# A change to a kernel

A Trainium2 kernel in raw Bass. Each change is traced through the code before it is run; then its result is given, and at the end why.

## The inputs

From the reference program:

~~~python
D_MODEL = 1024
BATCH = 1
SEQ = 1024
DEPTH = 2
QBLOCK = 128
WINDOW = 128
EPS = 1e-6
ROPE_THETA = 10000.0
MLA_HEADS = D_MODEL // 128
MLA_Q_RANK = D_MODEL // 4
MLA_KV_RANK = D_MODEL // 8
MLA_NOPE = 64
MLA_ROPE = 32
MLA_V = 64
SWA_HEADS = D_MODEL // 128
SWA_KV_HEADS = SWA_HEADS // 4
SWA_HEAD_DIM = 64
FOX_HEADS = D_MODEL // 64
FOX_HEAD_DIM = 64
FOX_WIDTH = FOX_HEADS * FOX_HEAD_DIM
FORGET_BIAS_INIT = 2.0
EVEN_WIDTH = MLA_HEADS * MLA_V + SWA_HEADS * SWA_HEAD_DIM
EVEN_SPLITS = (MLA_Q_RANK, MLA_KV_RANK, MLA_ROPE, SWA_HEADS * SWA_HEAD_DIM,
               SWA_KV_HEADS * SWA_HEAD_DIM, SWA_KV_HEADS * SWA_HEAD_DIM, EVEN_WIDTH)
ODD_SPLITS = (FOX_WIDTH, FOX_WIDTH, FOX_WIDTH, FOX_HEADS, FOX_WIDTH)
N_EVEN = (DEPTH + 1) // 2
N_ODD = DEPTH // 2
DEPTH_2 = 1
MIX_WIDTH = D_MODEL
MLSTM_WIDTH = D_MODEL // 2
MLSTM_HEADS = 4
MLSTM_HEAD_DIM = MLSTM_WIDTH // MLSTM_HEADS
CHUNK = 64
CONV_WIDTH = 4
POOL_WIDTH = MIX_WIDTH - MLSTM_WIDTH
MEM_LEN = 256
def setup_inputs(seed=0):
    out = dict(first_inputs(seed))
    for name, value in second_inputs(seed + 1).items():
        if name != "x":
            out[name + "_2"] = value
    return out
def setup_inputs(seed=0):
    import zlib
    import numpy as np
    out = dict(_drawn_inputs(seed))
    spreads = {}
    factors = {'e_g_in': 3.056,
     'e_g_q_a': 8.0,
     'e_g_kv_a': 8.0,
     'e_sinks': 36.514,
     'b_i_2': 64.0,
     'head_norm_g_2': 4.912,
     'router_bias_2': 2.912,
     'ln_moe_b_2': 2.853,
     'o_g_in': 8.0,
     'o_b_f': 5.364,
     'pool_scale_2': 3.677}
    for name, (base, spread) in spreads.items():
        noise = np.random.default_rng([zlib.crc32(name.encode()), seed]).standard_normal(out[name].shape)
        drawn = base * np.exp(spread * noise) if base else spread * noise
        out[name] = __import__('jax').numpy.asarray(drawn.astype(out[name].dtype))
    for name, factor in factors.items():
        out[name] = (out[name] * factor).astype(out[name].dtype)
    return out
~~~

## The kernel

This version passes the check below. Parts that the changes do not touch are left out, as marked.

~~~python
from contextlib import ExitStack
import concourse.bass as bass
from concourse import mybir
F32 = mybir.dt.float32
BF16 = mybir.dt.bfloat16
I32 = mybir.dt.int32
U32 = mybir.dt.uint32
ALU = mybir.AluOpType
ACT = mybir.ActivationFunctionType
AXX = mybir.AxisListType.X
MUL, ADD, SUB, MAX, MIN = ALU.mult, ALU.add, ALU.subtract, ALU.max, ALU.min
S = 1024
D = 1024
NT = 8
# ... lines 15 to 36 left out
C_TI = 896
# ... lines 38 to 42 left out
KW = 256
class Event:
    def __init__(self, sem, base=0):
        self.sem, self.base, self.n = sem, base, 0
    def block(self, n):
        at = self.n
        self.n += n
        return at
    def again(self, n=0):
        at = self.block(n)
        return Event(self.sem, self.base + at)
class Waits:
# ... lines 55 to 60 left out
    def wait_ge(self, event, value):
        if value > self.seen.get(id(event), 0):
            self.eng.wait_ge(event.sem, event.base + value)
            self.seen[id(event)] = value
class Chain:
    def __init__(self, eng, sem):
        self.eng, self.sem, self.n = eng, sem, 0
# ... lines 68 to 72 left out
def program(nc, x, positions, e_g_in, e_w_in, e_g_q_a, e_w_q_up, e_g_kv_a, e_w_kv_up, e_sinks, e_w_out,
# ... lines 74 to 78 left out
    with ctx:
        def event(name):
            return Event(ctx.enter_context(nc.semaphore(name)))
        vec, act, pe, pool, sync = nc.vector, nc.scalar, nc.tensor, nc.gpsimd, nc.sync
        A = ctx.enter_context(nc.sbuf_tensor("arena", [128, 52920], F32))
# ... lines 84 to 87 left out
        PUT = ctx.enter_context(nc.sbuf_tensor("places", [128, 32], I32))
        stacks = ctx.enter_context(nc.sbuf_tensor("stacks", [128, 52], F32))
        STACK, STACK2 = stacks[:, 0:16], stacks[:, 16:52]
        FLG = ctx.enter_context(nc.sbuf_tensor("flag", [128, 1], I32))
        posi = ctx.enter_context(nc.sbuf_tensor("posi", [128, 8], I32))
        x1 = nc.dram_tensor("x1_scratch", (S, D), F32).ap()
        x2 = nc.dram_tensor("x2_scratch", (S, D), F32).ap()
# ... lines 95 to 100 stand in the diff
            a = top[0]
            top[0] += int(words)
            assert top[0] <= 52920, top[0]
            return A[:, a:a + int(words)]
        HT = area(32 * KW).rearrange("p (k s) -> p k s", k=8)
        OT = area(32 * KW).rearrange("p (k s) -> p k s", k=8)
        WR = [area(16 * KW) for _ in range(4)]
        X0 = top[0]
        XB = [area(4 * KW) for _ in range(3)]
        SCR = area(60 * KW)
        CST = area(C_N)
# ... lines 112 to 114 left out
        def scr(kb, words):
            return SCR[:, int(kb * KW):int(kb * KW) + words]
        def bank(b, n=1):
            return PS[:, 512 * b:512 * (b + n)]
        def cols(buf, t):
            return buf[:, :, 128 * t:128 * t + 128]
        def tiled(buf, k):
            return buf.rearrange("p (k c) -> p k c", k=k)
# ... lines 123 to 167 left out
        V = Waits(vec)
        C = Waits(act)
        P = Waits(pe)
        G = Waits(pool)
        Y = Waits(sync)
# ... lines 173 to 176 left out
        xn_done, x_turned = event("tile_normed"), event("tile_turned")
        ht_a, ht_v = event("turned_out_by_act"), event("turned_out_by_dve")
        proj_done, res_done = event("projected"), event("added")
        d_x = [event(f"x_landed_{i}") for i in range(3)]
        d_sx = [event(f"x_stored_{i}") for i in range(3)]
        d_sn = [event(f"normed_stored_{i}") for i in range(2)]
# ... lines 183 to 193 left out
        def load(dst, src, event):
            sync.dma_start(dst, src, allow_slow_non_contiguous=True).then_inc(event.sem, 16)
# ... lines 196 to 217 left out
        for e in (sq_done, eps_done, pow_done, xn_done, ht_a, ht_v):
# ... lines 219 to 223 left out
        def sp_entry():
            wi = e_w_in[0]
            load(XB[0], x[0][0:128, :], d_x[0])
            load(GN, row(e_g_in[0]), d_ge)
# ... lines 228 to 236 left out
            for t in range(3, NT):
                Y.wait_ge(xn_done, t - 2)
# ... lines 239 to 311 left out
        def pe_entry():
            P.wait_ge(d_c, 16)
            for i in range(NT + 2):
                if i == 1:
                    P.wait_ge(const_done, 3)
                if i < NT:
                    P.wait_ge(xn_done, i + 1)
# ... lines 319 to 339 left out
        def act_entry_squares(t):
            C.wait_ge(d_x[t % 3], 16 * (t // 3 + 1))
            C.wait_ge(x_turned, 2 * t - 2)
            act.activation(XN[t % 2], XB[t % 3], ACT.Square, scale=1.0 / 32.0,
                           accum_out=ent[t % 3][:, 0:1]).then_inc(sq_done.sem, 1)
        def act_entry():
            act_entry_squares(0)
            act_entry_squares(1)
            for i in range(NT + 2):
                if i >= 2:
# ... lines 350 to 354 left out
                    act.activation(cn[:, 256:384], lb[:, 256:384], ACT.Square, scale=128.0 ** -0.5,
                                   accum_out=s[:, 1:2]).then_inc(lat_sq.sem, 1)
                if i < NT:
                    C.wait_ge(x_turned, 2 * i + 1)
                    act.activation(HT[:, 0:4, 128 * i:128 * i + 128], tiled(bank(4), 4), ACT.Copy).then_inc(ht_a.sem, 1)
# ... lines 360 to 366 left out
        def dve_entry_norm(t):
            V.wait_ge(pow_done, t + 1)
            vec.scalar_tensor_tensor(XN[t % 2], XB[t % 3], ent[t % 3][:, 2:3], GN, MUL, MUL).then_inc(xn_done.sem, 1)
# ... lines 370 to 461 left out
        def act_queries():
            meet(C, entry_over)
            for i in range(NT + 1):
# ... lines 465 to 467 left out
                if i < NT:
# ... lines 469 to 473 left out
                    act.activation(VM[:, i, :], gb, ACT.Copy, scale=0.5).then_inc(v_out.sem, 1)
                if i >= 1:
                    t = i - 1
                    C.wait_ge(q_turned, 2 * t + 1)
                    act.activation(QT8[0:96, 0:4, 128 * t:128 * t + 128], tiled(bank(4)[0:96, :], 4),
                                   ACT.Copy).then_inc(qt_a.sem, 1)
# ... lines 480 to 510 left out
        class Pairs:
# ... lines 512 to 544 left out
            def turned(self, eng, key):
# ... lines 546 to 596 left out
        def act_pairs(st, exponentials, filler):
            for s in range(st.n + 1):
                if s < st.n:
                    exponentials(s)
                if s >= 1:
                    for dst, src in turned_out(st, C, s - 1, 0):
                        act.activation(dst, src, ACT.Copy).then_inc(pt_a.sem, 1)
                filler(s)
                if s >= 1:
                    for dst, src in turned_out(st, C, s - 1, 1):
                        act.activation(dst, src, ACT.Copy).then_inc(pt_a.sem, 1)
                    if s % 4 == 0 and st.by_act(("o", s // 4 - 1)):
                        st.turned(C, ("o", s // 4 - 1))
                        C.wait_ge(og_done, st.og + s // 4 - 1)
                        act.activation(st.GRT, bank(5), ACT.Copy).then_inc(pt_a.sem, 1)
# ... lines 612 to 643 left out
        def act_gate(src, u, free):
            C.wait_ge(gate_done, free)
            act.activation(GE[u % 2][:, 0:128], src, ACT.Tanh, scale=0.5).then_inc(f_a.sem, 1)
# ... lines 647 to 740 left out
        def act_mla_exponentials(s):
            n, a8 = 128 * (s % 8 + 1), at8[s % 6]
            for h in range(2):
# ... lines 744 to 747 left out
                act.activation(mla.weights(s, h)[:, 0:n], bank(2 * h, 2)[:, 0:n], ACT.Exp, bias=a8[:, h:h + 1],
                               accum_out=a8[:, 2 + h:3 + h]).then_inc(ex_done.sem, 1)
# ... lines 750 to 815 left out
        def act_swa_unit(unit, b):
# ... lines 817 to 824 left out
            elif kind == "v":
                act.activation(VS[:, j, :], bank(b)[:, 0:128], ACT.Copy, scale=0.5).then_inc(f_a.sem, 1)
# ... lines 827 to 902 left out
        def act_swa():
# ... lines 904 to 906 left out
            for s in range(32 + 3):
                if s < 32:
# ... lines 909 to 911 left out
                    for h in range(2):
                        act.activation(sw3[:, h, lo:256], sw3[:, h, lo:256], ACT.Exp, bias=a8[:, h:h + 1],
                                       accum_out=a8[:, 4 + h:5 + h])
# ... lines 915 to 1017 left out
        def act_out_squares(st, i, stored):
# ... lines 1019 to 1022 left out
            act.activation(XN[i % 2], XB[i % 3], ACT.Square, scale=1.0 / 32.0,
                           accum_out=ent[i % 3][:, 0:1]).then_inc(sq_done.sem, 1)
# ... lines 1025 to 1038 left out
        class PairStep:
# ... lines 1040 to 1055 left out
            def rows(self, t, k):
                return OT[:, 4 * k:4 * k + 4, 128 * t:128 * t + 128]
            def bank(self, p, i):
                return bank((7 * (p - self.first) + i) % 4)
# ... lines 1060 to 1092 left out
        def pe_out_pairs(st, names, before, more=None, ahead=None, late={}, begun=0, behind=None, turned=None):
# ... lines 1094 to 1132 left out
        def act_pairs_rms(st, before, stored, made=0, ahead=None):
# ... lines 1134 to 1150 left out
        def act_pairs_ln(st, before, xb, ahead=None, between=None, behind=None):
# ... lines 1152 to 1201 left out
        def dve_pairs_rms(st, names, before, xb, gains, made=0):
# ... lines 1203 to 1241 left out
        def pool_pairs(st, names, before, xb, root_of, last=None):
# ... lines 1243 to 1335 left out
        NLK = tiled(XB[2][:, 0:128], 8)
# ... lines 1337 to 1467 left out
        def pe_fox_unit(unit, ks=range(8)):
# ... lines 1469 to 1476 left out
        def act_fox_unit(unit):
# ... lines 1478 to 1480 left out
            act.activation((QF, KF)[j][0][:, 512 * n:512 * n + 512], fox_bank(unit), ACT.Copy,
                           scale=(0.125, 1.0)[j]).then_inc(ring_a.sem, 1)
# ... lines 1483 to 1688 left out
        def act_fox_scores(u, blocks):
            p, g = u // 2, u % 2
            for b, h in blocks:
                if b < 4 * g:
# ... lines 1693 to 1695 left out
                    act.activation(sx(g, h, b, 0)[:, 0, :], fox_bank(("s", u, b, h)), ACT.Identity,
                                   bias=NLK[:, b, 2 * p + h:2 * p + h + 1]).then_inc(ring_a.sem, 1)
# ... lines 1698 to 1914 left out
            def bank(self, key):
                i = self.of[key][0]
                if self.first is not None:
                    return bank(self.first if i == 0 else 6 + (i - 1) % 2)
                return bank(6 + i % 2)
# ... lines 1920 to 1950 left out
        PSC = stats(4)
# ... lines 1952 to 2065 left out
        def act_mix_tanh(h, w):
            C.wait_ge(conv_done, 2 * h + w + 1)
            C.wait_ge(silu_done, 2 * h + w)
            act.activation(EX, CV[h % 2][w], ACT.Tanh, scale=0.5).then_inc(conv_exp.sem, 1)
        def act_mix_qk(h, w, n):
# ... lines 2071 to 2073 left out
            act.activation(zb[:, 3 + 512 * n:515 + 512 * n], mix.bank(("qk"[w], h, n)), ACT.Copy).then_inc(f_a.sem, 1)
        def act_mix_vo(h, t):
# ... lines 2076 to 2080 left out
            act.activation(VO[h % 2][:, t, 130:258], zb[:, 128:256], ACT.Tanh, scale=0.5).then_inc(f_a.sem, 1)
# ... lines 2082 to 2154 left out
        def act_mix_gates_1():
# ... lines 2156 to 2160 left out
            act.activation(EXg, EXg, ACT.Ln, bias=1.0).then_inc(gate_act.sem, 1)
# ... lines 2162 to 2282 left out
        def act_mix_turned(i):
            h, t = i // 8, i % 8
            C.wait_ge(hn_turned, i + 1)
            act.activation(OT[:, h, 128 * t:128 * t + 128], bank(4)[:, 0:128], ACT.Copy).then_inc(hn_out.sem, 1)
        def act_mixer():
# ... lines 2288 to 2305 left out
            for s in range(32 + 1):
                if s < 32:
                    h, t = s // 8, s % 8
                    C.wait_ge(em_mask, s + 1)
                    act.activation(EM[s % 4], EM[s % 4], ACT.Exp, bias=GC[:, t, h:h + 1]).then_inc(em_exp.sem, 1)
# ... lines 2311 to 2417 left out
        def act_pools(s):
            for piece in POOLS.get(s, ()):
                if piece[0] == "u":
# ... lines 2421 to 2426 left out
                    act.activation(UP[1 - g % 2][:, 512 * n:512 * n + 512], mix.bank(piece), ACT.Copy).then_inc(f_a.sem, 1)
                else:
                    g = piece[1]
                    C.wait_ge(z_done, 24)
                    for n in range(2):
                        mix.made(C, ("pm", g, n))
                        act.activation(OT[:, 4 + g, 512 * n:512 * n + 512], mix.bank(("pm", g, n)), ACT.Identity,
                                       scale=PSC[:, g:g + 1]).then_inc(f_a.sem, 1)
# ... lines 2435 to 2455 left out
        lnst = [stats(18) for _ in range(3)]
# ... lines 2457 to 2464 left out
        def sp_out_ln(st, src, *dst, late=None):
            for t in range(NT):
                if t == NT - 1 and late is not None:
                    late()
                Y.wait_ge(xn_done, st.xn + t + 1)
                for d in dst:
                    sync.dma_start(d[128 * t:128 * t + 128, :], XN[t % 2]).then_inc(d_sn[t % 2].sem, 16)
                if t + 3 < NT:
                    load_tile(src, t + 3, st)
        def dve_layer_norm(st, t, gains, stored, per):
# ... lines 2475 to 2477 left out
            if t >= 2:
                V.wait_ge(d_sn[t % 2], stored[t % 2] + per * (t // 2))
# ... lines 2480 to 2482 left out
            if t == NT - 1:
                vec.scalar_tensor_tensor(xn[:, 0:512], xn[:, 0:512], s[:, 15:16], BN_L[:, 0:512], MUL,
                                         ADD).then_inc(xn_half.sem, 1)
                vec.scalar_tensor_tensor(xn[:, 512:1024], xn[:, 512:1024], s[:, 15:16], BN_L[:, 512:1024], MUL,
                                         ADD).then_inc(xn_done.sem, 1)
            else:
                vec.scalar_tensor_tensor(xn, xn, s[:, 15:16], BN_L, MUL, ADD).then_inc(xn_done.sem, 1)
        def dve_pairs_ln(st, names, before, gains, stored, per=16):
            meet(V, before)
            for name in names:
                landed(V, name)
            dve_pair_right(st)
            for p in range(4):
                dve_pair(st, p, 1)
                dve_pair(st, p, 2)
                if p:
                    dve_turned(st, 2 * p - 2)
                dve_pair(st, p, 3)
                if p:
                    dve_turned(st, 2 * p - 1)
                dve_pair(st, p, 4)
                V.wait_ge(res_done, st.res + 2 * p + 1)
                dve_layer_stats(lnst[2 * p % 3], XB[2 * p % 3])
                dve_layer_norm(st, 2 * p, gains, stored, per)
                dve_pair(st, p, 5)
                dve_pair(st, p, 6)
                V.wait_ge(res_done, st.res + 2 * p + 2)
                dve_layer_stats(lnst[(2 * p + 1) % 3], XB[(2 * p + 1) % 3])
                dve_layer_norm(st, 2 * p + 1, gains, stored, per)
            dve_turned(st, 7)
# ... lines 2513 to 2555 left out
        cross_over = over(ox_a, ox_v, px_a, px_v, xo_done, xv_done, px_turned)
# ... lines 2557 to 2590 left out
        def act_cross_quad(n):
            C.wait_ge(qx_made, 7 * n + 1)
            act.activation(cross_places(n)[0], bank(7 * n % 4), ACT.Copy, scale=1.0 / 16.0).then_inc(qx_first.sem, 1)
# ... lines 2594 to 2661 left out
        def pe_cross():
# ... lines 2663 to 2679 left out
            for s in range(NT + 2):
# ... lines 2681 to 2688 left out
                for c in CROSS_VALUES.get(s, ())[:2]:
# ... lines 2690 to 2696 left out
                for c in CROSS_VALUES.get(s, ())[2:]:
# ... lines 2698 to 2710 left out
        def act_cross_values(g, c):
            if c % 2 == 0:
                C.wait_ge(xv_done, 8 * g + c + 1)
                act.activation(OT[:, c, 512 * g:512 * g + 512], bank(6), ACT.Copy).then_inc(ox_a.sem, 1)
# ... lines 2715 to 2718 left out
        def act_cross_memory():
            for t in range(2):
                for half in range(2):
                    C.wait_ge(mem_turned, 2 * t + half + 1)
                    act.activation(MT[:, 4 * half:4 * half + 4, 128 * t:128 * t + 128], tiled(bank(4 + half), 4),
                                   ACT.Copy).then_inc(mem_a.sem, 1)
        def act_cross_keys(j, c):
            xu.made(C, ("k", j, c))
            act.activation(KX[:, 4 * j + c, :], xu.bank(("k", j, c))[:, 0:256], ACT.Copy).then_inc(f_a.sem, 1)
# ... lines 2728 to 2731 left out
        def act_cross():
# ... lines 2733 to 2739 left out
            for s in range(NT + 2):
                for c in CROSS_VALUES.get(s, ())[:2]:
                    act_cross_values(*c)
                if 1 <= s <= NT:
                    t = s - 1
                    C.wait_ge(px_turned, 2 * t + 1)
                    act.activation(HT[:, 0:4, 128 * t:128 * t + 128], tiled(bank(4), 4), ACT.Copy).then_inc(px_a.sem, 1)
                if s < NT:
# ... lines 2748 to 2750 left out
                    for h in range(4):
                        m = act.activation(PX[s % 2][:, 256 * h:256 * h + 256], sc[:, 256 * h:256 * h + 256], ACT.Exp,
                                           bias=e[:, h:h + 1], accum_out=e[:, 4 + h:5 + h])
                    m.then_inc(xe_done.sem, 1)
                for c in CROSS_VALUES.get(s, ())[2:]:
                    act_cross_values(*c)
        def dve_cross():
# ... lines 2758 to 2766 left out
            for s in range(NT + 2):
# ... lines 2768 to 2771 left out
                for c in CROSS_VALUES.get(s, ())[:2]:
# ... lines 2773 to 2784 left out
                        m = vec.tensor_scalar(w, w, e[:, 8 + h:9 + h], None, MUL)
                    m.then_inc(xo_done.sem, 1)
                for c in CROSS_VALUES.get(s, ())[2:]:
                    dve_cross_values(*c)
        out4 = PairStep(False, w_o4, [scr(24, 2048), scr(32, 2048), scr(2, 2048)],
# ... lines 2790 to 2796 stand in the diff
        RS = [OT[:, n, 0:512] for n in range(2)]
        RBs = scr(0.5, 16)
        IO = scr(0.5625, 128)
        d_r = d_aug[3].again()
        WD = [scr(24, 2048), scr(32, 2048)]
        d_d = [d.again() for d in d_aug[0:2]]
# ... lines 2803 to 2806 left out
        def load_down(e):
            load_k(tiled(WD[e % 2], 2), w_down_2[0][ORDER[e]], d_d[e % 2])
        def sp_out4():
# ... lines 2810 to 2812 left out
            meet(Y, cross_over)
            for d, n in x3_stored:
                Y.wait_ge(d, n)
            load(GN_L, row(ln_x_g_2[0]), d_g)
            load(BN_L, row(ln_x_b_2[0]), d_g)
            for t in range(3):
                load_tile(x3, t, out4)
            load(WF[:, :, 0:16], router_w_2.rearrange("(k p) c -> p k c", p=128), d_r)
            load(RBs, row(router_bias_2), d_r)
            load(IO, cst[:, C_N:C_N + 128], d_r)
            def first_down():
# ... lines 2824 to 2830 stand in the diff
            P.wait_ge(d_r, 48)
            if t == 3:
                pe_shares(4, bank(7), WF, 0)
            elif t == 5:
                pe_route_sum(0, range(4))
            elif t == 6:
# ... lines 2837 to 2839 left out
            elif t == 7:
# ... lines 2841 to 2849 left out
        def act_route_most():
            act_shares(5, RS[1], bank(7), 0, 384)
            C.wait_ge(r_done, 7)
            act.activation(SCO[:, 0:112], bank(6)[:, 0:112], ACT.Exp, scale=-1.0).then_inc(r_exp.sem, 1)
# ... lines 2854 to 2867 left out
        GSL, WHO = rt(32), rt(32)
# ... lines 2869 to 2879 left out
        def act_route():
            act_shares(6, RS[1], bank(4), 384, 512)
            C.wait_ge(r_done, NT)
            act.activation(SCO[:, 112:128], bank(5)[:, 112:128], ACT.Exp, scale=-1.0).then_inc(r_exp.sem, 1)
            C.wait_ge(r_lo, 1)
            act.activation(tiled(WHERE, 16)[:, :, 32:64], tiled(BLK, 16), ACT.Identity,
                           scale=CST[:, C_TI:C_TI + 1]).then_inc(r_lo.sem, 1)
# ... lines 2887 to 2904 left out
        def dve_route():
# ... lines 2906 to 2911 left out
            for i_ in range(2):
                vs(vec.tensor_scalar(HIC[:, 8 * i_:8 * i_ + 8], CST[:, C_TI:C_TI + 8], CST[:, C_TI:C_TI + 1], -float(S),
# ... lines 2914 to 3006 left out
            vec.tensor_scalar(IDX[:, :], WHO, float(S), None, ADD).then_inc(r_index.sem, 1)
            vs(vec.scalar_tensor_tensor(GSL, WHO, 0.0, KIND, ALU.is_ge, MUL))
            vs.done()
            vec.scalar_tensor_tensor(PUT[:, :], WHO, float(S), GSL, ADD, ADD).then_inc(r_index.sem, 1)
# ... lines 3011 to 3033 left out
        def dve_slot_gates():
# ... lines 3035 to 3046 left out
            vec.tensor_reduce(GSL, bank(6)[:, 0:96].rearrange("p (i c) -> p c i", c=32), AXX, ADD).then_inc(gs_done.sem, 1)
# ... lines 3048 to 3051 left out
        OTf = [OT[:, k, :] for k in range(8)]
        XG = OTf[0:4]
        XT = [tiled(A[:, 12288 + 2048 * i:12288 + 2048 * i + 8 * NS], 8) for i in range(2)]
        d_xg = [event(f"rows_landed_{i}") for i in range(4)]
        d_put = event("rows_added_to_tokens")
        xg_turned, xt_a, xt_v = event("rows_turned"), event("rows_out_by_act"), event("rows_out_by_dve")
        gu_half, gu_done, ge_exp, ht_done = event("gate_projected"), event("up_projected"), event("gate_tanh"), event("hidden")
        dn_done, ys_a, ys_v = event("down_projected"), event("down_out_by_act"), event("down_out_by_dve")
# ... lines 3060 to 3063 left out
        def column(i):
            e = ORDER[2 * (i // 3)]
            return (2 * e, 2 * (e + 4), 2 * e + 1)[i % 3]
        def gather(j):
            c = block_of(j)
            G.wait_ge(xg_turned, 2 * (j - 3))
            pool.indirect_dma_start(out=XG[j % 4], out_offset=None, in_=x4,
# ... lines 3071 to 3136 stand in the diff
            G.wait_ge(eps_done, n_eps + u + 1)
# ... lines 3138 to 3148 stand in the diff
        def pool_unit_put(u):
            c = unit_column(u)
# ... lines 3151 to 3167 stand in the diff
            for d, n in x4_stored:
                G.wait_ge(d, n)
            meet(G, out4_over)
            G.wait_ge(r_index, 1)
# ... lines 3172 to 3234 stand in the diff
                P.wait_ge(xt_a, j)
                P.wait_ge(xt_v, j)
            turn_tile(XG[j % 4], xg_turned, turned_bank(j), turned_bank(j) + 1)
        def turned_bank(j):
            return 2 if j == 1 else 4
        def pe_moe_down(x):
# ... lines 3241 to 3244 left out
            P.wait_ge(ys_v, i - 1)
# ... lines 3246 to 3251 left out
            m.then_inc(dn_done.sem, 1)
            if x % 2:
                i += 1
                P.wait_ge(ys_a, min(i - 1, 21))
                P.wait_ge(ys_v, i - 1)
# ... lines 3257 to 3262 left out
                m.then_inc(dn_done.sem, 1)
        def pe_moe():
# ... lines 3265 to 3269 left out
            for x in range(17):
                y = x // 2
                if x < 16:
# ... lines 3273 to 3282 left out
                    m.then_inc(gu_done.sem, 1)
# ... lines 3284 to 3290 left out
        def moe_turned(eng, copy, j, k0, src, done):
            y = j // 3
            if j % 3 == 1:
                eng.wait_ge(gu_done, 2 * y)
                for side in range(2):
                    m = copy(XT[side][:, k0:k0 + 4, 128:192], tiled(src, 4)[:, :, 64 * side:64 * side + 64])
            else:
                x = 2 * y + j % 3 // 2
                eng.wait_ge(gu_done, x - 1)
                m = copy(XT[x % 2][:, k0:k0 + 4, 0:128], tiled(src, 4))
            m.then_inc(done.sem, 1)
        def act_moe_turned(j):
            C.wait_ge(xg_turned, 2 * j + 1)
            moe_turned(C, lambda dst, src: act.activation(dst, src, ACT.Copy), j, 0, bank(turned_bank(j)), xt_a)
# ... lines 3305 to 3310 left out
        def act_moe():
# ... lines 3312 to 3315 left out
            for x in range(17):
                if x < 16:
                    C.wait_ge(gu_half, x + 1)
                    C.wait_ge(ht_done, x - 1)
                    act.activation(GEX[x % 2], bank(0)[:, 0:2 * NS], ACT.Tanh, scale=0.5).then_inc(ge_exp.sem, 1)
                for u in units_at(x, "gated"):
# ... lines 3322 to 3324 left out
                for u in units_at(x, "turned"):
                    act_unit(u)
                for i in moe_downs(x):
                    if i < 21:
                        c = column(i)
                        C.wait_ge(dn_done, i + 1)
                        C.wait_ge(gs_done, 1)
                        C.wait_ge(d_put, 48 * ((i - 3) // 3 + 1))
                        act.activation(YS[i % 3][:, 0:512], bank((2, 6)[i % 2]), ACT.Identity,
# ... lines 3334 to 3340 stand in the diff
            moe_turned(V, vec.tensor_copy, j, 4, bank(turned_bank(j) + 1), xt_v)
        def dve_moe():
            meet(V, out4_over)
            for j in range(2):
                dve_moe_turned(j)
            dve_slot_gates()
            for x in range(17):
                if x < 16:
# ... lines 3349 to 3352 left out
                    for u in units_at(x, "gated"):
                        dve_unit(u)
                    V.wait_ge(gu_done, x + 1)
                    V.wait_ge(dn_done, 3 * ((x - 3) // 2 + 1))
# ... lines 3357 to 3359 left out
                for u in units_at(x, "turned"):
                    dve_unit(u)
                for i in moe_downs(x):
                    if i < 21:
                        c = column(i)
                        V.wait_ge(dn_done, i + 1)
                        V.wait_ge(d_put, 48 * ((i - 3) // 3 + 1))
                        vec.tensor_scalar(YS[i % 3][:, 512:1024], bank((3, 7)[i % 2]), GSL[:, c:c + 1], None, MUL).then_inc(ys_v.sem, 1)
# ... lines 3368 to 3383 stand in the diff
        fb_z, fb_h, fb_t, fb_tc, fb_y, fb_add, fb_x = (
            e.again() for e in (proj_done, ht_done, xg_turned, xt_a, dn_done, res_done, ge_exp))
        fb_mean, fb_sq, fb_eps, fb_pow, fb_xn = (e.again() for e in (mean_known, last_sq, eps_done, pow_done, xn_done))
        fb_end, fb_st, fb_step, fb_x4 = event("all_summed"), event("all_stored"), event("all_step"), event("all_tokens_landed")
        vf = Chain(vec, fb_step.sem)
        gw3 = v3(GWt, 16)
# ... lines 3390 to 3396 stand in the diff
            Y.wait_ge(gu_done, 16)
            Y.wait_ge(dn_done, 24)
            load(OT, x4.rearrange("(t p) c -> p t c", p=128), fb_x4)
            for e in range(16):
# ... lines 3401 to 3408 left out
        def pe_all():
            for e in range(16):
                wb, wd = tiled(WR[e % 2], 8), tiled(WD[e % 2], 2)
                P.wait_ge(fb_w[e % 2], 48 * (e // 2 + 1))
                for t in range(NT):
                    i = 8 * e + t
                    P.wait_ge(fb_h, i - 1)
                    if i == 0:
                        P.wait_ge(ys_a, 21)
                        P.wait_ge(ys_v, 24)
# ... lines 3419 to 3434 left out
        def act_all():
            for i in range(128):
                C.wait_ge(fb_z, i + 1)
                C.wait_ge(fb_t, i - 1)
                act.activation(HS[i % 2][:, 256:512], bank(6 + i % 2)[:, 0:256], ACT.Exp, scale=-1.0).then_inc(fb_x.sem, 1)
                C.wait_ge(fb_t, i + 1)
                C.wait_ge(fb_y, i - 1)
                act.activation(HF[i % 2], bank(4 + i % 2)[:, 0:256], ACT.Copy).then_inc(fb_tc.sem, 1)
            C.wait_ge(fb_add, 128)
            for t in range(NT):
                C.wait_ge(fb_xn, t)
                C.wait_ge(fb_sq, t)
                act.activation(XB[2], OTf[t], ACT.Copy, scale=-1.0 / D, accum_out=lnst[0][:, 1:2]).then_inc(fb_mean.sem, 1)
                C.wait_ge(fb_mean, t + 1)
                act.activation(XB[2], OTf[t], ACT.Square, bias=lnst[0][:, 1:2], accum_out=lnst[0][:, 2:3]).then_inc(fb_sq.sem, 1)
        def pool_all():
            for t in range(NT):
                G.wait_ge(fb_eps, t + 1)
                root(lnst[0][:, 4:5], lnst[0][:, 3:4]).then_inc(fb_pow.sem, 1)
        def dve_all():
# ... lines 3455 to 3470 left out
            for t in range(NT):
                a, o = lnst[0], HT[:, t, :]
                V.wait_ge(fb_mean, t + 1)
                vf(vec.scalar_tensor_tensor(o, OTf[t], a[:, 1:2], XB[0], ADD, MUL))
                V.wait_ge(fb_sq, t + 1)
                vec.tensor_scalar(a[:, 3:4], a[:, 2:3], 1.0 / D, LN_EPS / ALPHA ** 2, MUL, ADD).then_inc(fb_eps.sem, 1)
                V.wait_ge(fb_pow, t + 1)
                vf.done()
                vec.scalar_tensor_tensor(o, o, a[:, 4:5], XB[1], MUL, ADD).then_inc(fb_xn.sem, 1)
            V.wait_ge(fb_xn, NT)
            vec.memset(GSL, 0.0).then_inc(fb_end.sem, 1)
        def all_end(eng):
            eng.wait_ge(fb_end, 1)
# ... lines 3484 to 3490 stand in the diff
            sp_fox_first()
            sp_out1()
            sp_fox()
            sp_out2()
# ... lines 3495 to 3499 left out
        def pe_program():
# ... lines 3501 to 3504 left out
            pe_out_pairs(out1, ("out 1a", "out 1b"), swa_nearly_over, ahead=pe_fox_ahead, behind=pe_fox_behind, begun=1,
                         late={(1, 0): lambda: meet(P, swa_over)})
            pe_fox()
            pe_out_pairs(out2, out2_names, fox_nearly_over, ahead=pe_mixer_ahead, behind=pe_mixer_behind,
                         late={(1, 3): lambda: P.wait_ge(res_done, out2.res + 2), (2, 0): lambda: P.wait_ge(st_out, 16)})
            pe_mixer()
            pe_out_pairs(out3, ("out 3a", "out 3b"), mix_used, ahead=pe_cross_ahead,
                         late={(0, 1): pe_mix_last_30, (0, 3): pe_mix_last_31, (3, 0): lambda: P.wait_ge(hn_out, 32),
                               (3, 5): lambda: pe_cross_memory(0), (3, 6): lambda: pe_cross_memory(1)},
                         turned=lambda: P.wait_ge(mem_a, 4))
            pe_cross()
            pe_out_pairs(out4, ("out 4a", "out 4b"), cross_over, pe_route)
            pe_route_slots()
            pe_moe()
        def act_program():
# ... lines 3520 to 3529 left out
            act_pairs_ln(out4, cross_over, x_out4, act_route_most, act_route_ahead)
            act_route()
            act_moe()
        def dve_program():
# ... lines 3534 to 3536 left out
            dve_swa()
            dve_pairs_rms(out1, ("out 1a", "out 1b"), swa_over, x_out1, g_out1 + 16)
            dve_fox()
            dve_pairs_rms(out2, out2_names, fox_over, x_out2, g_out2 + 16, 1)
# ... lines 3541 to 3547 stand in the diff
            pool_entry()
            pool_pairs(out1, ("out 1a", "out 1b"), swa_nearly_over, x_out1, pool_rms_root, lambda: meet(G, swa_over))
            pool_fox()
            pool_rms_root(out2, 0)
# ... lines 3552 to 3556 left out
            pool_pairs(out4, ("out 4a", "out 4b"), cross_over, x_out4, pool_ln_root)
# ... lines 3558 to 3603 left out
def kernel(**inputs):
# ... lines 3605 to 3610 left out
    for name in _INS:
        a = _np.ascontiguousarray(inputs[name])
        arrays[f"in_{name}_dram"] = a
        args.append(nc.dram_tensor(f"in_{name}_dram", a.shape, _mybir.dt.from_np(a.dtype), kind="ExternalInput").ap())
    a = constants()
    arrays["in_tables_dram"] = a
    args.append(nc.dram_tensor("in_tables_dram", a.shape, _mybir.dt.from_np(a.dtype), kind="ExternalInput").ap())
    args.append(nc.dram_tensor("out_0_dram", (1, S, D), F32, kind="ExternalOutput").ap())
# ... lines 3619 to 3621 left out
~~~

## The check

Each version is built for the chip and then run in the instruction-level simulator with its race detector on. The run must end, and the outputs must be finite and agree with the reference within bounds. A version can fail by a data race, a semaphore race, a deadlock, NaN or inf, wrong values, a read of memory that it has not written, or a refusal by the build. The simulator fills memory that was never written with NaN and refuses most reads of bytes that still belong to an earlier tile.

## Change 1, to the kernel above

~~~diff
--- before.py
+++ after.py
@@ -95,6 +95,7 @@
         x3 = nc.dram_tensor("x3_scratch", (S, D), F32).ap()
         x4 = nc.dram_tensor("x4_scratch", (S, D), F32).ap()
         x5 = nc.dram_tensor("x5_scratch", (S, D), F32).ap()
+        x6 = nc.dram_tensor("x6_scratch", (S, D), F32).ap()
         decay_rows = nc.dram_tensor("decay_scratch", (4, S), F32).ap()
         top = [0]
         def area(words):
@@ -2790,7 +2791,7 @@
                         [[scr(10 + 6 * i + 2 * j, 512) for j in range(3)] for i in range(2)], [scr(22, 512), scr(40, 512), scr(42, 512)])
         g_out4 = d_g.block(32)
         x_out4 = x_block()
-        s_out4 = [d.block(32 * 4) for d in d_sn]
+        s_out4 = [d.block(48 * 4) for d in d_sn]
         x4_stored = over(*d_sn)
         r_done = event("routed")
         out4_over = over(res_done, xn_done, ht_a, ht_v, x_turned, r_done) + out4.over
@@ -2824,7 +2825,7 @@
                 Y.wait_ge(out4.made, 28)
                 load_down(0)
                 load_down(1)
-            sp_out_ln(out4, x3, x4, x5, late=first_down)
+            sp_out_ln(out4, x3, x4, x5, x6, late=first_down)
             load_expert(2)
             load_expert(3)
         def pe_route(t):
@@ -3071,66 +3072,72 @@
                                     in_offset=bass.IndirectOffsetOnAxis(ap=IDX[:, c:c + 1].bitcast(U32), axis=0),
                                     bounds_check=S - 1, oob_is_err=False
                                     ).then_inc(d_xg[j % 4].sem, 16)
-        UNITS = NT + 6
+        UNITS = NT + 9
         mean_known, last_sq, last_gain = event("mean_known"), event("last_squares"), event("last_gained")
         n_eps, n_pow, n_xn = eps_done.block(UNITS), pow_done.block(UNITS), xn_done.block(UNITS)
         mean_known.block(UNITS)
         last_sq.block(UNITS)
-        d_in = [d.again() for d in (*d_x, *d_sn)] + [event(f"sum_landed_{t}") for t in range(5, NT)]
-        d_out = event("output_stored")
+        d_in = [d.again() for d in (*d_x, d_sn[0])]
+        d_out, d_written = d_sn[1].again(), event("rows_written")
         for d_ in d_xg:
             d_.block(96)
-        d_base = [d.again() for d in d_xg] + [event(f"last_rows_landed_{i}") for i in range(2)]
+        d_base = [d.again() for d in d_xg] + [event(f"last_rows_landed_{i}") for i in range(5)]
         FREE = [[WR[turns[i]][:, 1024 * k:1024 * k + 1024] for k in range(4)] for i in range(3)]
+        hole = A[:, 12288:16384].rearrange("p (a b) -> p a b", a=2)[:, :, 1536:2048]
         def unit(u):
-            if u < NT:
-                return FREE[0][u] if u < 4 else scr(56, 1024) if u == 4 else FREE[1][u - 5]
-            return FREE[2][u - NT] if u < NT + 3 else OTf[u - NT - 3]
+            if u < 4:
+                return hole if u % 2 else tiled(scr(56, 1024), 2)
+            place = FREE[0][u - 4] if u < NT else FREE[1 + (u - NT) // 3][(u - NT) % 3] if u < NT + 6 else OTf[u - NT - 6]
+            return tiled(place, 2)
+        def rows(u):
+            return unit(u).rearrange("p a b -> p (a b)")
         def unit_column(u):
-            return column(u - NT + 18)
+            return column(u - NT + 15)
         def units_at(x, place):
-            return {(13, "turned"): (0, 1), (14, "gated"): (3,), (14, "turned"): (4,), (15, "gated"): (7,)}.get((x, place), ())
+            return {(10, "gated"): (0,), (10, "turned"): (1,), (12, "gated"): (2,), (12, "turned"): (3,), (13, "gated"): (4,),
+                    (13, "turned"): (5,), (14, "gated"): (7,), (14, "turned"): (8,)}.get((x, place), ())
         def units_behind(i):
-            return {18: (2,), 19: (5,), 20: (6,)}.get(i, ())
+            return {18: (6,), 19: (9,), 20: (10,)}.get(i, ())
         def load_unit(t):
-            load(unit(t), x5[128 * t:128 * t + 128, :], d_in[t])
+            load(unit(t), tiled(x5[128 * t:128 * t + 128, :], 2), d_in[t % 4])
         def store_unit(t):
             Y.wait_ge(xn_done, n_xn + t + 1)
-            sync.dma_start(out[0][128 * t:128 * t + 128, :], unit(t)).then_inc(d_out.sem, 16)
+            sync.dma_start(tiled(out[0][128 * t:128 * t + 128, :], 2), unit(t)).then_inc(d_out.sem, 16)
         def act_unit(u):
             a = lnst[u % 3]
             if u < NT:
-                C.wait_ge(d_in[u], 16)
-            elif u < NT + 3:
+                C.wait_ge(d_in[u % 4], 16 * (u // 4 + 1))
+            elif u < NT + 6:
                 C.wait_ge(d_base[u - NT], 16)
             else:
-                C.wait_ge(ys_v, u - NT + 19)
+                C.wait_ge(ys_v, u - NT + 16)
             C.wait_ge(xn_done, n_xn + u - 2)
             C.wait_ge(last_sq, u)
-            act.activation(XB[2], unit(u), ACT.Copy, scale=-1.0 / D, accum_out=a[:, 1:2]).then_inc(mean_known.sem, 1)
+            act.activation(tiled(XB[2], 2), unit(u), ACT.Copy, scale=-1.0 / D, accum_out=a[:, 1:2]).then_inc(mean_known.sem, 1)
             C.wait_ge(mean_known, u + 1)
-            act.activation(XB[2], unit(u), ACT.Square, bias=a[:, 1:2], accum_out=a[:, 2:3]).then_inc(last_sq.sem, 1)
+            act.activation(tiled(XB[2], 2), unit(u), ACT.Square, bias=a[:, 1:2], accum_out=a[:, 2:3]).then_inc(last_sq.sem, 1)
         def dve_unit_gain(u):
             a = lnst[u % 3]
             V.wait_ge(d_g, g_moe + 32)
             V.wait_ge(last_sq, u + 1)
             vec.tensor_scalar(a[:, 3:4], a[:, 2:3], 1.0 / D, LN_EPS / ALPHA ** 2, MUL, ADD).then_inc(eps_done.sem, 1)
-            vec.scalar_tensor_tensor(unit(u), unit(u), a[:, 1:2], XB[0], ADD, MUL).then_inc(last_gain.sem, 1)
+            vec.scalar_tensor_tensor(unit(u), unit(u), a[:, 1:2], tiled(XB[0], 2), ADD, MUL).then_inc(last_gain.sem, 1)
         def dve_unit_out(u):
             V.wait_ge(pow_done, n_pow + u + 1)
             V.wait_ge(last_gain, u + 1)
-            vec.scalar_tensor_tensor(unit(u), unit(u), lnst[u % 3][:, 4:5], XB[1], MUL, ADD).then_inc(xn_done.sem, 1)
+            vec.scalar_tensor_tensor(unit(u), unit(u), lnst[u % 3][:, 4:5], tiled(XB[1], 2), MUL, ADD).then_inc(xn_done.sem, 1)
         def dve_unit(u):
             dve_unit_gain(u)
-            if u:
+            if u < NT or u == NT + 2:
+                dve_unit_out(u)
+            elif u not in (NT, NT + 3):
                 dve_unit_out(u - 1)
         def dve_rows_added(i):
-            c, z = column(i), unit(i - 21 + NT + 3)
+            c, z = column(i), unit(i - 15 + NT)
             V.wait_ge(dn_done, i + 1)
-            V.wait_ge(d_base[i - 18], 16)
+            V.wait_ge(d_base[i - 15], 16)
             for h in range(2):
-                m = vec.scalar_tensor_tensor(z[:, 512 * h:512 * h + 512], bank((2, 6)[i % 2] + h), GSL[:, c:c + 1],
-                                             z[:, 512 * h:512 * h + 512], MUL, ADD)
+                m = vec.scalar_tensor_tensor(z[:, h], bank((2, 6)[i % 2] + h), GSL[:, c:c + 1], z[:, h], MUL, ADD)
             m.then_inc(ys_v.sem, 1)
         def pool_unit_root(u):
             a = lnst[u % 3]
@@ -3138,11 +3145,11 @@
             root(a[:, 4:5], a[:, 3:4]).then_inc(pow_done.sem, 1)
         def pool_unit_rows(u):
             c = unit_column(u)
-            if u < NT + 3:
-                G.wait_ge(gu_done, 15)
+            if u < NT + 6:
+                G.wait_ge(gu_done, 14 + (u - NT) // 3)
             else:
                 G.wait_ge(xg_turned, 48)
-            pool.indirect_dma_start(out=unit(u), out_offset=None, in_=x5[0:S, :],
+            pool.indirect_dma_start(out=rows(u), out_offset=None, in_=x6,
                                     in_offset=bass.IndirectOffsetOnAxis(ap=IDX[:, c:c + 1].bitcast(U32), axis=0),
                                     bounds_check=S - 1, oob_is_err=False
                                     ).then_inc(d_base[u - NT].sem, 16)
@@ -3151,17 +3158,17 @@
             if u < NT + 3:
                 G.wait_ge(d_out, 128)
             else:
-                G.wait_ge(d_put, 384)
+                G.wait_ge(d_written, 48 * ((u - NT) // 3))
             G.wait_ge(xn_done, n_xn + u + 1)
             pool.indirect_dma_start(out=out[0], out_offset=bass.IndirectOffsetOnAxis(
-                ap=PUT[:, c:c + 1].bitcast(U32), axis=0), in_=unit(u), in_offset=None,
-                bounds_check=S - 1, oob_is_err=False).then_inc(d_put.sem, 16)
+                ap=PUT[:, c:c + 1].bitcast(U32), axis=0), in_=rows(u), in_offset=None,
+                bounds_check=S - 1, oob_is_err=False).then_inc(d_written.sem, 16)
         def pool_put(i):
             c = column(i)
             G.wait_ge(ys_a, i + 1)
             G.wait_ge(ys_v, i + 1)
             G.wait_ge(d_put, 48 * (i // 3))
-            pool.indirect_dma_start(out=x5, out_offset=bass.IndirectOffsetOnAxis(
+            pool.indirect_dma_start(out=x5 if i < 12 else x6, out_offset=bass.IndirectOffsetOnAxis(
                 ap=PUT[:, c:c + 1].bitcast(U32), axis=0), in_=YS[i % 3], in_offset=None,
                 bounds_check=S - 1, oob_is_err=False, compute_op=ADD).then_inc(d_put.sem, 16)
         def pool_moe():
@@ -3172,63 +3179,97 @@
             for j in range(4):
                 gather(j)
             G.wait_ge(r_index, 2)
-            for y in range(7):
+            def gathers(y):
                 for j in range(3 * y + 4, min(3 * y + 7, 24)):
                     gather(j)
-                if y < 6:
-                    for i in range(3 * y, 3 * y + 3):
-                        pool_put(i)
+            for y in range(4):
+                gathers(y)
+                for i in range(3 * y, 3 * y + 3):
+                    pool_put(i)
+            gathers(4)
+            pool_put(12)
             pool_unit_root(0)
             pool_unit_root(1)
-            for d in d_in:
+            pool_put(13)
+            pool_put(14)
+            gathers(5)
+            pool_put(15)
+            pool_unit_root(2)
+            pool_unit_root(3)
+            pool_put(16)
+            pool_put(17)
+            gathers(6)
+            pool_unit_root(4)
+            G.wait_ge(d_put, 288)
+            for u in (8, 9, 10):
+                pool_unit_rows(u)
+            pool_unit_root(5)
+            for d in d_base[0:3]:
                 G.wait_ge(d, 16)
             pool_put(18)
-            for u in (2, 3, 4):
+            for u in (6, 7, 8):
                 pool_unit_root(u)
             pool_put(19)
-            pool_unit_root(5)
+            pool_unit_root(9)
             pool_put(20)
-            pool_unit_root(6)
+            pool_unit_root(10)
+            for u in (8, 9, 10):
+                pool_unit_put(u)
             G.wait_ge(d_put, 336)
-            for u in (8, 11, 9, 12, 10, 13):
+            for u in (11, 14, 12, 15, 13, 16):
                 pool_unit_rows(u)
-            pool_unit_root(7)
-            pool_unit_root(8)
-            pool_unit_root(9)
-            pool_unit_put(8)
-            pool_unit_root(10)
-            pool_unit_put(9)
-            pool_unit_put(10)
             pool_unit_root(11)
             pool_unit_root(12)
             pool_unit_put(11)
             pool_unit_root(13)
             pool_unit_put(12)
             pool_unit_put(13)
+            pool_unit_root(14)
+            pool_unit_root(15)
+            pool_unit_put(14)
+            pool_unit_root(16)
+            pool_unit_put(15)
+            pool_unit_put(16)
         def sp_moe():
             meet(Y, out4_over)
             for d, n in x4_stored:
                 Y.wait_ge(d, n)
             load(XB[0], row(ln_moe_g_2[0]), d_g)
             load(XB[1], row(ln_moe_b_2[0]), d_g)
-            for x in range(1, 13):
+            def expert_ahead(x):
                 Y.wait_ge(gu_done, x)
                 load_expert(x + 3)
+            def down_ahead(x):
                 Y.wait_ge(dn_done, 3 * ((x - 1) // 2 + 1))
                 load_down(x + 1)
-            Y.wait_ge(d_put, 288)
-            for t in range(5):
+            for x in range(1, 9):
+                expert_ahead(x)
+                down_ahead(x)
+            expert_ahead(9)
+            Y.wait_ge(d_put, 192)
+            load_unit(0)
+            load_unit(1)
+            store_unit(0)
+            store_unit(1)
+            down_ahead(9)
+            down_ahead(10)
+            Y.wait_ge(d_out, 32)
+            load_unit(2)
+            load_unit(3)
+            expert_ahead(10)
+            expert_ahead(11)
+            store_unit(2)
+            Y.wait_ge(gu_done, 13)
+            for t in range(4, NT):
                 load_unit(t)
-            Y.wait_ge(gu_done, 14)
-            for t in range(5, NT):
-                load_unit(t)
-            for t in range(3):
+            store_unit(3)
+            down_ahead(11)
+            expert_ahead(12)
+            down_ahead(12)
+            for t in range(4, NT):
                 store_unit(t)
-            Y.wait_ge(dn_done, 21)
-            load_down(14)
-            load_down(15)
-            for t in range(3, NT):
-                store_unit(t)
+            down_ahead(13)
+            down_ahead(14)
         def pe_moe_turn(j):
             P.wait_ge(d_xg[j % 4], 16 * (j // 4 + 1))
             if j != 1:
@@ -3334,7 +3375,7 @@
                                        scale=GSL[:, c:c + 1]).then_inc(ys_a.sem, 1)
                     for u in units_behind(i):
                         act_unit(u)
-            for u in range(NT, UNITS):
+            for u in range(NT + 3, UNITS):
                 act_unit(u)
         def dve_moe_turned(j):
             V.wait_ge(xg_turned, 2 * j + 2)
@@ -3368,16 +3409,16 @@
                     for u in units_behind(i):
                         dve_unit(u)
                 if x == 15:
-                    dve_unit(8)
+                    dve_unit(11)
                     dve_rows_added(21)
-                    dve_unit(9)
-                    dve_unit(10)
+                    dve_unit(12)
+                    dve_unit(13)
             dve_rows_added(22)
             dve_rows_added(23)
-            dve_unit(11)
-            dve_unit(12)
-            dve_unit(13)
-            dve_unit_out(13)
+            dve_unit(14)
+            dve_unit(15)
+            dve_unit(16)
+            dve_unit_out(16)
         fb_w = [d.again() for d in d_w[0:2]]
         for d_, n_ in ((xg_turned, 48), (xt_a, 24), (ht_done, 16), (dn_done, 24), (ge_exp, 16)):
             d_.block(n_)
@@ -3390,7 +3431,7 @@
         HS = [scr(40 + 2 * i, 512) for i in range(2)]
         HF = [scr(44 + 2 * i, 256) for i in range(2)]
         def sp_all():
-            Y.wait_ge(d_put, 432)
+            Y.wait_ge(d_written, 144)
             Y.wait_ge(d_out, 128)
             Y.wait_ge(xn_done, n_xn + UNITS)
             Y.wait_ge(xg_turned, 48)
@@ -3484,7 +3525,7 @@
             eng.wait_ge(fb_st, 16 * NT)
         def sp_last():
             Y.wait_ge(d_out, 128)
-            Y.wait_ge(d_put, 432)
+            Y.wait_ge(d_written, 144)
         def sp_program():
             sp_entry()
             sp_window()
@@ -3541,7 +3582,7 @@
             dve_mixer()
             dve_pairs_ln(out3, ("out 3a", "out 3b"), mix_read, g_out3 + 32, s_out3)
             dve_cross()
-            dve_pairs_ln(out4, ("out 4a", "out 4b"), cross_over, g_out4 + 32, s_out4, 32)
+            dve_pairs_ln(out4, ("out 4a", "out 4b"), cross_over, g_out4 + 32, s_out4, 48)
             dve_route()
             dve_moe()
         def pool_program():
~~~

### Trace

1. The diff, hunk by hunk.
- DRAM scratch x6 is added. `s_out4` blocks grow to 48*4, out4 stores each tile to x4, x5 and x6, and `dve_pairs_ln` for out4 gets per = 48.
- UNITS goes from 14 to 17. `d_in` becomes four reused events, `d_out` reuses `d_sn[1]`, `d_written` is new, and `d_base` has nine events.
- `unit(u)` moves to `hole`, scr(56), FREE and OTf. `units_at`, `units_behind`, `load_unit`, `store_unit` and `act_unit` are renumbered.
- `dve_unit` gets a new rule for calling `dve_unit_out`, and `dve_rows_added` is rebased.
- Pool row gathers read x6, puts to the output count `d_written`, and puts with i >= 12 go to x6.
- `pool_moe` and `sp_moe` are reordered. The act and dve tails and the final waits are renumbered.

2. out4 stores. Each parity has 4 tiles with 3 stores of 16, so 192 = 48*4. Before tile t, DVE waits for 48*(t//2), which is every store of the earlier tiles of that parity. `d_sn[1].again()` is taken after that block, and `meet`-style waits on `x4_stored` precede MoE work. This count agrees.

3. Hole bytes. XT[i] covers A[12288+2048i : +8*NS]. The slice 64*side..+64 in columns 128:192 suggests NS = 192, so 1536 words, and the hole takes words 1536:2048 of each half. XG uses OTf[0:4], words 8192 to 12287. There is no overlap. The view is [128,2,512], and x5 rows, XB[0], XB[1] and XB[2] are tiled to the same shape. OTf[0..2] for units 14..16 is gathered after xg_turned 48, the last turn of XG.

4. FREE. Units 4..7 load after gu_done 13, units 8..10 gather after gu_done 14 and units 11..13 after 15. These follow the release of weights for experts 12, 13 and 14 if `turns` names those buffers. The line defining `turns` is left out, but the previous 14 and 15 thresholds for FREE[1] and FREE[2] agree.

5. x5 against x6. Puts 0..11 add into x5 and puts 12..20 into x6. Is the sum complete? It needs every token to have its experts in only one half. Rows 21..23 were already added one at a time, which suggests exclusive groups. The routing lines and ORDER are left out, so nothing is concluded.

6. Order in `sp_moe`. Stores 0 and 1 wait for units 0 and 1, done at x = 10. The loads they hold back are down 10 and later, while down 9 was issued by down_ahead(8). Unit 3 (x = 12) holds back down_ahead(11), which loads down 12, used by the downs of a later trip. No cycle appears here.

7. `d_in[3]` reuse. Unit 3 is loaded with `d_in[3]`, and unit 7 too. Between them SP waits for gu_done 10, 11, 13 and for xn_done of unit 2. Store_unit(3) comes after load_unit(7). Is load 3 known to have landed? ACT looks at it only at (12,"turned"), after its tanh of x = 12, and none of SP's waits implies that. The Trainium skill says two DMAs in flight on one semaphore can fill each other's count. So the wait for 16 in act_unit(3) can, on some schedule, be met by increments of load 7. This is a real weakness, depending on a load 3 that is still in flight two experts later. For d_in[0..2], store_unit(0..2) precede the second load and close the question.

8. Early pool roots. DVE waits on root(0) at (10,"gated"), behind put(12). Put 12 needs ys 13, and i = 12 belongs to down 8. The seventeen trips over sixteen experts, and dve_rows_added(21) at x = 15, place down x-1 in trip x, so i = 12 is done at x = 9. Root(2) is behind put(15), done at x = 11. Root(4) is behind put(17), done at x = 12. Root(5) is behind gu_done 14, which PE reaches without unit 5. Root(6) is behind put(18), whose product precedes unit 6. These do not block.

9. `dve_unit` run by hand, with NT = 8:
`if u < NT or u == NT + 2: dve_unit_out(u)`
`elif u not in (NT, NT + 3): dve_unit_out(u - 1)`
- u = 0..7: outs 0..7, so 8 increments of xn_done past n_xn.
- u = 8: gain only.
- u = 9: out(8), count 9.
- u = 10: the first branch, out(10), count 10. The elif is not taken, so out(9) is not called.
- u = 11: gain only.
- u = 12: out(11); u = 13: out(12); u = 14: out(13); u = 15: out(14); u = 16: out(15). Then `dve_unit_out(16)`.
Is out(9) called elsewhere? The only other direct call printed in the diff is `dve_unit_out(16)`. The gaps in dve_moe were not altered by this change, and the full count would be 17 = UNITS while the above gives 16.

10. The consequence on Pool. `pool_unit_put(8)` waits for n_xn + 9, met by out(8). `pool_unit_put(9)` waits for n_xn + 10, met by out(10), so a unit 9 that has its gain but not its root would be scattered. `pool_unit_put(10)` waits for n_xn + 11.
The eleventh increment has to come from out(11). That is in dve_unit(12), after gain of 11. act_unit(11) waits for `d_base[3]` >= 16, which is incremented by pool_unit_rows(11). Pool issues `pool_unit_rows(11)` only after put(10) in its in-order program. DVE at x = 15 stands in dve_unit(11) on last_sq 12, ACT stands on d_base[3], and Pool stands on xn_done. The ring is closed.

11. The same miscount at the end, if that ring were absent: put(16) needs n_xn + 17 and only 16 increments exist. The fallback path waits for n_xn + UNITS as well.

12. Ranking. The missing out(9) stops the run on every schedule: Pool, ACT and DVE wait on each other at put(10). The `d_in[3]` reuse comes earlier in time, but bites only if load 3 is still outstanding when load 7 goes out, or if the detector insists on a proof of order. The certain fault ranks first, so the forecast is a hang, with a semaphore race as the alternative.

Verdict before the run: it deadlocks (chance of passing: 3 in 100).

### Result

The version failed with a semaphore race.

~~~text
SemaphoreRace: SP (I-465) increments semaphore 122:normed_stored_0 from 336 to 352 and is not ordered after Activation (I-10348)'s wait for it >= 336, which can be met by SP (I-452) (incremented it to 336) and also by this update: on hardware the wait may pass after either.
~~~

## Trying a fix

Step 7 found it: the Activation wait for 336 is `act_unit(3)` on `d_in[3]`, now `d_sn[0].again()`. I-452 is the load of unit 3 and I-465 that of unit 7, issued before `store_unit(3)`. Step 9's missing `dve_unit_out(9)` is a separate slip, mended as well.

~~~diff
--- before.py
+++ after.py
@@ -3129,8 +3129,8 @@
         def dve_unit(u):
             dve_unit_gain(u)
+            if u > NT and u != NT + 3:
+                dve_unit_out(u - 1)
             if u < NT or u == NT + 2:
                 dve_unit_out(u)
-            elif u not in (NT, NT + 3):
-                dve_unit_out(u - 1)
         def dve_rows_added(i):
             c, z = column(i), unit(i - 15 + NT)
@@ -3260,8 +3260,8 @@
             expert_ahead(11)
             store_unit(2)
+            store_unit(3)
             Y.wait_ge(gu_done, 13)
             for t in range(4, NT):
                 load_unit(t)
-            store_unit(3)
             down_ahead(11)
             expert_ahead(12)
~~~

`store_unit(3)` waits for `dve_unit_out(3)`, which follows ACT's squares and so its wait for 336; load 7 then comes after that wait. Unit 3 needs none of loads 4 to 7, so the earlier store should close no ring. Unit 10 now gives out(9) and then out(10), making 17 increments. Left-out routing, which decides whether columns 15 to 23 cover every token in x6, and byte overlap in the new places remain the risks. Chance of passing: 72 in 100.

The patched version failed with a semaphore race.

~~~text
SemaphoreRace: PE (I-7885) waits for semaphore $227 rows_landed_2 >= 96, which can be met by Pool (I-17183) (incremented it to 96) and also by Pool (I-17200) (incremented it to 112): on hardware the wait may pass after either.
~~~

### A second try, on top of the first

The first fault is gone; another that it hid shows. `rows_landed_2` is `d_xg[2]`: gathers 2, 6, 10, 14, 18 and 22 take it to 96, which PE awaits in `pe_moe_turn(22)`. `d_base[2]` is the same semaphore again, and `pool_unit_rows(10)` raises it to 112. The change issues that gather behind `d_put` 288 and `gu_done` 14. `gather(23)` proves only `xg_turned` 40, tiles 0 to 19, so nothing orders I-17200 after PE's wait for tile 22 or after its counted landing. The repair must keep early units off `d_xg`. Listing the five fresh events first gives units 8 to 12 their own. Units 13 to 16 then reuse `d_xg`, and Pool issues them all after `pool_unit_rows(14)` has waited for `xg_turned` 48. Delaying units 8 to 10 would undo their early gather. Unit 9 on `d_xg[1]` is covered too.

~~~diff
--- before.py
+++ after.py
@@ -3082,5 +3082,5 @@
         for d_ in d_xg:
             d_.block(96)
-        d_base = [d.again() for d in d_xg] + [event(f"last_rows_landed_{i}") for i in range(5)]
+        d_base = [event(f"last_rows_landed_{i}") for i in range(5)] + [d.again() for d in d_xg]
         FREE = [[WR[turns[i]][:, 1024 * k:1024 * k + 1024] for k in range(4)] for i in range(3)]
         hole = A[:, 12288:16384].rearrange("p (a b) -> p a b", a=2)[:, :, 1536:2048]
~~~

Pool's order is 11, 14, 12, 15, 13, 16, so each reuse of `d_xg` follows the wait for 48, by which PE has passed its waits on all 24 row tiles. Every reader indexes `d_base` by unit, the bases stay at 96 and the number of semaphores is unchanged. A hidden fault may remain in the new places, or in the split of the sums between x5 and x6. Chance of passing: 80 in 100.

The patched version passed the check.

The run confirms that both reported races are gone and all waits are met; it was not run on a chip. The patch cures the fault: units 13 to 16 take `d_xg` only behind `xg_turned` 48, and the early gathers stay. No run tested the `dve_unit` hunk alone. The first try's `store_unit(3)` also holds back loads 4 to 6, though only load 7 shares `d_in[3]`. The second try's "must keep early units off `d_xg`" is stricter than needed. Unit 8 on `d_xg[0]` was already ordered, because `gu_done` 14 counts expert 13, whose projection needs tile 20, the last tile on that semaphore. The early gather that lacked a proof was that of unit 10. Whether the split of the sums between x5 and x6 is right in general rests on left-out routing lines; the run shows only that it held for these inputs.

## Why change 1 failed

The deciding rule is that, where DMAs raise one semaphore, an increment which a wait did not count must be ordered after that wait, or after the increments that it counted. The Trainium skill's page on DMA gives the ground: two DMAs in flight on one semaphore can fill each other's count. Before the change each of the eight output units had its own event in `d_in`, and Pool's row gathers came behind `d_put` 336. The change made units 3 and 7 share `d_in[3]` with nothing to order load 7, and it added three row gathers ahead of the others, behind `d_put` 288, so that the reuse of `d_xg[2]` lost its proof of order. On a chip unit 3 could be read with part of its rows not landed, if load 3 is still in flight when load 7 starts. That window is narrow and was not run.

The trace in hindsight. Step 7 found the reported pair and its cause. Step 12 then ranked it second, saying it bites "only if load 3 is still outstanding when load 7 goes out". It also named the other case, "or if the detector insists on a proof of order", but gave it too little weight. The detector asks for a proven order, not for a late transfer, and loads 4 to 7 are issued before Pool can reach `pool_unit_put(10)`, so the race is met first.

The missing `dve_unit_out(9)` of steps 9 and 10 holds on the printed lines. It would hang later (not run), and the patched version calls it.

Step 1 lists the nine events of `d_base` and step 10 names `d_base[3]`, but no step checked the reuse of `d_xg` in its first four entries. Three of them served units 8 to 10, which the change gathers early. The first try missed it as well, and its run showed it.

To carry over. When a change shares one DMA semaphore between two loads, or moves the second of them forward, find what orders the second load's increments after the first load's waiter has passed, or after the first load has fully landed. Either one is enough. Rank an unproven order by where it is met in the program, not by how unlikely the late transfer is.
